# A change to a kernel

A Trainium2 kernel in Tile. Each change is traced through the code before it is run; then its result is given, and at the end why.

## The inputs

From the reference program:

~~~python
D_MODEL = 1024
BATCH = 1
SEQ = 512
DEPTH = 2
N_A_LAYERS = DEPTH // 2
N_B_LAYERS = DEPTH - N_A_LAYERS
PLE_DIM = 256
SSM_DIM = D_MODEL
SSM_GROUP_DIM = 16
SSM_GROUPS = SSM_DIM // SSM_GROUP_DIM
SSM_STATE = 64
SSM_CHUNK = 128
N_HEADS = 8
HEAD_DIM = 64
Q_BLOCK = 128
REL_BUCKETS = 32
REL_MAX_EXACT = REL_BUCKETS // 2
REL_MAX_DIST = 128
D_FF = 2816
CONV_WIDTH = 3
NEG_INF = -1e30
EPS = 1e-6
kernel_name = "yoco_s5_diffattn_convffn_hybrid"
~~~

The reference program's inputs, by name, type and shape:

~~~text
x: float32 [1, 512, 1024]
p: float32 [2, 1, 512, 256]
ssm_norm: float32 [1, 1024]
ssm_w_in: float32 [1, 1024, 1024]
ssm_log_dt: float32 [1, 64]
ssm_lambda_re: float32 [1, 64, 64]
ssm_lambda_im: float32 [1, 64, 64]
ssm_b_re: float32 [1, 64, 64, 16]
ssm_b_im: float32 [1, 64, 64, 16]
ssm_c_re: float32 [1, 64, 16, 64]
ssm_c_im: float32 [1, 64, 16, 64]
ssm_d: float32 [1, 1024]
ssm_w_glu: float32 [1, 1024, 2048]
kv_norm: float32 [1024]
kv_w: float32 [1024, 2048]
k_norm: float32 [64]
attn_norm: float32 [1, 1024]
attn_w_q: float32 [1, 1024, 1024]
q_norm: float32 [1, 64]
lambda_q1: float32 [1, 64]
lambda_k1: float32 [1, 64]
lambda_q2: float32 [1, 64]
lambda_k2: float32 [1, 64]
subln: float32 [1, 128]
attn_w_o: float32 [1, 1024, 1024]
rel_bias: float32 [32, 8]
ffn_norm: float32 [2, 1024]
ffn_w_up: float32 [2, 1024, 5632]
ffn_conv_w: float32 [2, 3, 5632]
ffn_conv_b: float32 [2, 5632]
ffn_w_down: float32 [2, 2816, 1024]
ple_norm: float32 [2, 1024]
ple_w_gate: float32 [2, 1024, 1024]
ple_w_proj: float32 [2, 256, 1024]
~~~

## The kernel

This version passes the check below. Parts that the changes do not touch are left out, as marked.

~~~python
import math
from contextlib import ExitStack, nullcontext
import numpy as np
import concourse.bass as bass
import concourse.tile as tile
from concourse import mybir
from concourse.masks import make_identity
F32 = mybir.dt.float32
F32R = mybir.dt.float32r
BF16 = mybir.dt.bfloat16
AF = mybir.ActivationFunctionType
ALU = mybir.AluOpType
AX = mybir.AxisListType
PSUM = bass.MemoryType.PSUM
P = 128
D = 1024
T = 512
NT = T // P
KD = D // P
DFF = 2816
NF = DFF // P
PLE = 256
EPS = 1e-6
NH = 8
SSM_GROUPS = 64
HD = 64
REL = 32
NEG_INF = -1e30
BANKS = {"mm": 2, "sc": 2, "aux": 2, "tp": 2}
U1 = {0: (0, 1), 1: (2, 3, 4), 2: (5, 6, 7)}
LAM_INIT = 0.8 - 0.6 * math.exp(-0.3)
def two_pi_parts():
    a = math.floor(2 * math.pi * 2 ** 9) / 2 ** 9
    b = math.floor((2 * math.pi - a) * 2 ** 21) / 2 ** 21
    return a, b, 2 * math.pi - a - b
MAGIC = 1.5 * 2.0 ** 23
TWO_PI = two_pi_parts()
LN2 = (math.floor(math.log(2.0) * 2 ** 14) / 2 ** 14, math.log(2.0) - math.floor(math.log(2.0) * 2 ** 14) / 2 ** 14)
PI_LOW = float(np.nextafter(np.float32(math.pi), np.float32(0)))
TURN = float(np.nextafter(np.float32(2 * math.pi), np.float32(0)))
class Trunk:
    def __init__(self, ctx, tc, io):
        self.tc, self.nc, self.io = tc, tc.nc, io
        nc = self.nc
        pool = lambda name, **k: ctx.enter_context(tc.tile_pool(name=name, **k))
# ... lines 46 to 49 left out
        self.ident = self.cpool.tile([P, P], F32, name="ident")
        make_identity(nc, self.ident)
        self.flip = self.cpool.tile([P, P], F32, name="flip")
        self.junk = self.cpool.tile([P, D], BF16, name="junk")
        self.mhalf = self.cpool.tile([P, 16], F32, name="mhalf")
        nc.vector.memset(self.mhalf, -0.5)
        nc.scalar.activation(self.junk[:, :16], self.mhalf, AF.Sin)
        self.cw = self.cpool.tile([P, 2 * NF, 4], F32, name="cw")
        self.neglam = self.cpool.tile([P, 1], F32, name="neglam")
        self.qgain = self.cpool.tile([P, 1], F32, name="qgain")
        self.gains = self.cpool.tile([P, 4, KD], F32, name="gains")
        self.xall = self.cpool.tile([P, NT, D], F32, name="x")
        self.x = [self.xall[:, t, :] for t in range(NT)]
        self.hTh = self.cpool.tile([P, KD, T], F32R, name="hTh")
        self.hTl = self.cpool.tile([P, KD, T], F32R, name="hTl")
        self.nw = self.nb = 0
        self.later, self.turns, self.last = [], [], None
    def bank(self, name, tag=None):
        if tag is None:
            tag = ("mm", "sc")[self.nb % 2]
            self.nb += 1
        return self.psum.tile([P, 512], F32, tag=tag, name=name, bufs=BANKS[tag])
    def stage(self, src):
        st = self.wpool.tile([P, 1024], F32, tag="wst", name=f"wst{self.nw}", bufs=5)
        self.nw += 1
        self.nc.sync.dma_start(st, src)
        return st
    def weight(self, src, g=None):
        return self.split(self.stage(src), g)
    def split(self, st, g=None):
        nc = self.nc
        hi = self.wpool.tile([P, 1024], F32R, tag="whi", name=f"hi_{st.name}")
        lo = self.wpool.tile([P, 1024], F32R, tag="wlo", name=f"lo_{st.name}")
# ... lines 83 to 91 left out
        return hi, lo
    def weights(self, src, g=None):
        return [self.weight(src[k], None if g is None else g[:, 2 * k:2 * k + 2]) for k in range(KD // 2)]
    def mm3(self, out, lhs, rhs, start, stop):
        nc = self.nc
        (ah, al), (bh, bl) = lhs, rhs
        nc.tensor.matmul(out, ah, bh, start=start, stop=False)
        nc.tensor.matmul(out, ah, bl, start=False, stop=False)
        nc.tensor.matmul(out, al, bh, start=False, stop=stop)
    def norm(self, nm):
        nc = self.nc
        g = self.npool.tile([P, D], F32, tag="gain", name=f"g_{nm}")
        nc.sync.dma_start(g, self.io[nm].broadcast_to([P, D]))
        def step(t):
            rs = self.npool.tile([P, 1], F32, tag="rs", name=f"rs_{nm}{t}", bufs=4)
            nc.gpsimd.tensor_tensor(rs, self.mean_square(t, nm), self.mhalf[:, 0:1], ALU.pow)
            xn = self.npool.tile([P, D], F32, tag="xn", name=f"xn_{nm}{t}")
            with self.tc.issue_after(self.turned.ins):
                nc.vector.scalar_tensor_tensor(xn, self.x[t], rs[:, 0:1], g, ALU.mult, ALU.mult)
            self.turns.append(lambda: [self.turn(xn, t, c, nm) for c in range(2)])
        return step
    def flush_turns(self, n=NT):
        todo, self.turns = self.turns[:n], self.turns[n:]
        for f in todo:
            f()
    def mean_square(self, t, nm):
        nc = self.nc
        ss = self.npool.tile([P, 1], F32, tag="ss", name=f"ss_{nm}{t}", bufs=4)
        nc.scalar.activation(self.junk, self.x[t], AF.Square, accum_out=ss)
        ms = self.npool.tile([P, 1], F32, tag="ms", name=f"ms_{nm}{t}", bufs=4)
        nc.vector.tensor_scalar(ms, ss, 1.0 / D, EPS, ALU.mult, ALU.add)
        return ms
    def turn(self, x, t, c, nm, tag="tp"):
        ps = self.bank(f"tp_{nm}{t}_{c}", tag)
        for j in range(4):
            k = 4 * c + j
            self.nc.tensor.transpose(ps[:, j * P:(j + 1) * P], x[:, k * P:(k + 1) * P], self.ident)
        self.split_hT(ps, 4 * c, t)
    def split_hT(self, ps, k, t):
        oh = self.hTh[:, k:k + 4, t * P:(t + 1) * P]
        ol = self.hTl[:, k:k + 4, t * P:(t + 1) * P]
        src = ps.rearrange("p (k t) -> p k t", k=4)
        self.copied = self.nc.scalar.copy(oh, src)
        self.turned = self.nc.vector.tensor_tensor(ol, src, oh.bitcast(F32), ALU.subtract)
    def load_conv(self, i):
        self.nc.sync.dma_start(self.cw, self.io["conv"][i])
    def ffn(self, i, nxt, order=(0, 1), before=None, after=None):
        nc, tc, io = self.nc, self.tc, self.io
        with ExitStack() as ctx:
            fp = ctx.enter_context(tc.tile_pool(name=f"ffn{i}", bufs=2))
            inter = {}
            for a, b in ((0, 12), (12, NF)):
# ... lines 144 to 155 left out
                for f in fs:
# ... lines 157 to 161 left out
                    ps = self.up_banks(i, f)
                    self.up(ps, w, slice(0, T))
                    inter[f] = self.conv_gate(i, f, fp, ps)
                for nb in range(2):
                    last = b == NF and nb == 1
                    n = nxt() if last else None
                    w = [self.weight(io["w_down"][i, nb, k // 2]) for k in range(a, b, 2)]
                    wk = lambda k: [p.rearrange("p (k n) -> p k n", k=2)[:, k % 2, :] for p in w[(k - a) // 2]]
                    po = [self.bank(f"dn{i}_{a}_{nb}_{t}") for t in range(NT)]
                    mid = a + 6 if last else b
                    def down(k, t):
                        self.mm3(po[t], [z[:, t * P:(t + 1) * P] for z in inter[k]], wk(k), k == a, k == b - 1)
# ... lines 174 to 176 left out
                    for t in range(NT):
                        for k in range(mid, b):
                            down(k, t)
                        if last and t:
                            n(t - 1)
                        self.add_x(t, nb, po[t])
# ... lines 183 to 185 left out
    def up_weights(self, i, f):
        return [self.weight(self.io["w_up"][i, f, c]) for c in range(2)]
    def up_banks(self, i, f):
        return [self.bank(f"up{i}_{f}_{s}") for s in range(2)]
    def up(self, ps, w, c, parts=(0, 1)):
        for s in parts:
            for k in range(KD):
                wk = [z.rearrange("p (k s n) -> p k s n", k=4, s=2)[:, k % 4, s, :] for z in w[k // 4]]
                self.mm3(ps[s][:, c], wk, (self.hTh[:, k, c], self.hTl[:, k, c]), k == 0, k == KD - 1)
    def conv_gate(self, i, f, fp, ps):
        nc = self.nc
        acc = []
        for s in range(2):
            n = f + s * NF
            c = fp.tile([P, T], F32, tag=f"acc{s}", name=f"acc{i}_{f}_{s}")
            nc.scalar.activation(c, ps[s], AF.Identity, bias=self.cw[:, n, 3:4], scale=self.cw[:, n, 2:3])
            nc.vector.scalar_tensor_tensor(c[:, 1:], ps[s][:, :T - 1], self.cw[:, n, 1:2], c[:, 1:], ALU.mult, ALU.add)
            nc.vector.scalar_tensor_tensor(c[:, 2:], ps[s][:, :T - 2], self.cw[:, n, 0:1], c[:, 2:], ALU.mult, ALU.add)
            acc.append(c)
        nc.scalar.activation(acc[0], acc[0], AF.Gelu_apprx_tanh)
        nc.vector.tensor_tensor(acc[1], acc[0], acc[1], ALU.mult)
        ih = fp.tile([P, T], F32R, tag="ih", name=f"ih{i}_{f}", bufs=14)
        il = fp.tile([P, T], F32R, tag="il", name=f"il{i}_{f}", bufs=14)
        nc.scalar.copy(ih, acc[1])
        nc.vector.tensor_tensor(il, acc[1], ih.bitcast(F32), ALU.subtract)
        return ih, il
    def ple(self, i, me, nxt=None):
        nc, tc, io = self.nc, self.tc, self.io
        with ExitStack() as ctx:
            pp = ctx.enter_context(tc.tile_pool(name=f"ple{i}", bufs=2))
            pT = self.weight(io["pT"][i])
            pk = lambda k, t: [z.rearrange("p (k t) -> p k t", k=2)[:, k, t * P:(t + 1) * P] for z in pT]
            for nb in range(2):
                n = nxt() if nb and nxt else None
                wp = self.weight(io["w_proj"][i, nb, 0])
                wpk = lambda k: [z.rearrange("p (k n) -> p k n", k=2)[:, k, :] for z in wp]
                w = self.weights(io["w_gate"][i, nb], self.gains[:, 2 + i])
                pg = [self.bank(f"pg{i}_{nb}_{t}") for t in range(NT)]
                early = NT if nxt else NT - 1
                if nb:
                    for t in range(early):
                        self.project_k(pg[t], w, t, 0, KD // 2)
                for t in range(NT):
                    pr = self.bank(f"pr{i}_{nb}_{t}", "aux")
                    for k in range(2):
                        self.mm3(pr, pk(k, t), wpk(k), k == 0, k == 1)
                    s = pp.tile([P, 512], F32, tag="sg", name=f"sg{i}_{nb}_{t}")
                    cols = [slice(0, 512)] if not nb or t < early else [slice(0, 256), slice(256, 512)]
                    for c in cols:
                        if c.start:
                            pg[t] = self.bank(f"pg{i}_{nb}_{t}b", "tp")
                        self.project_k(pg[t], w, t, KD // 2 if nb and t < early else 0, KD, c)
                        if n and t:
                            n(t - 1)
                        nc.scalar.activation(s[:, c], pg[t][:, c], AF.Sigmoid, scale=me.rs[:, t:t + 1])
                        nc.vector.tensor_tensor(s[:, c], pr[:, c], s[:, c], ALU.mult)
                        x = self.x[t][:, nb * 512:(nb + 1) * 512][:, c]
                        nc.vector.tensor_tensor(x, s[:, c], x, ALU.add)
                        if not nxt:
                            nc.sync.dma_start(io["out"][t, :, nb * 512:(nb + 1) * 512][:, c], x)
            if n:
                n(NT - 1)
            return n
    def ssm_load(self, sp):
        nc, io = self.nc, self.io
        xk = io["x"].rearrange("t p d -> (t p) d").rearrange("(k j) d -> k j d", j=4)
        par = sp.tile([P, 158], F32, name="s5", bufs=1)
        self.arena = [self.npool.tile([P, D], F32, tag="gain", name=f"arena{n}") for n in range(2)]
        nc.sync.dma_start(par, io["s5"])
        st = []
        for j in range(4):
            nc.sync.dma_start(self.x[j][:, :512], xk[:, j, :512])
            if j < 2:
                st.append(self.stage(io["w_in"][0, j]))
        for j in range(4):
            nc.sync.dma_start(self.x[j][:, 512:], xk[:, j, 512:])
            if j < 2:
                st.append(self.stage(io["w_in"][0, 2 + j]))
        self.gssm, self.maskS, self.dskip = par[:, :8], par[:, 8:10], par[:, 10:42]
        self.lr, self.li, self.grid, self.log_dt = par[:, 42:74], par[:, 74:106], par[:, 106:126], par[:, 126:]
        return st
    def ssm_params(self, sp):
        nc, io = self.nc, self.io
        n = [0, 0]
        arena, arena2 = self.arena
        def tl(shape=None):
            if shape is None:
                n[1] += 1
                o = 32 * (n[1] - 1)
                if o >= D:
                    assert o < D + 224
                    return arena2[:, o - D:o - D + 32]
                return arena[:, o:o + 32]
            n[0] += 1
            return sp.tile(list(shape), F32, name=f"sp{n[0]}", bufs=1)
        V, A_, S_, M_ = nc.vector, ALU.add, ALU.subtract, ALU.mult
        def tt(a, b, op, o=None):
            o = tl() if o is None else o
            V.tensor_tensor(o, a, b, op)
            return o
        def ts(a, s1, op0, s2=None, op1=None, o=None):
            o = tl() if o is None else o
            if op1 is None:
                V.tensor_scalar(o, a, s1, None, op0)
            else:
                V.tensor_scalar(o, a, s1, s2, op0, op1)
            return o
        lr, li, grid = self.lr, self.li, self.grid
        halfpi = self.halfpi = sp.tile([P, 1], F32, name="halfpi", bufs=1)
        V.memset(halfpi, math.pi / 2)
        itile = sp.tile([P, 32], mybir.dt.int32, name="sp_int", bufs=1)
        dt = self.exp(self.log_dt, tl, itile)
        mag = self.exp(tt(lr, dt, M_), tl, itile)
        th = tt(li, dt, M_)
        t = tl()
        turns = ts(th, 1.0 / (2 * math.pi), M_, MAGIC, A_, t)
# ... lines 302 to 310 left out
        nc.scalar.activation(sn, r, AF.Sin)
        nc.scalar.activation(cs, ab, AF.Sin, bias=halfpi[:, 0:1], scale=-1.0)
        co = self.co = tl((P, 2, 8, 2, 4, 4))
        pw = lambda i, n=1: [co[:, r, :, 1, :, i - 1:i - 1 + n] for r in range(2)]
# ... lines 315 to 317 left out
        def cmul(a, b, o):
            sh = list(o[0].shape)
            a = [z.broadcast_to(sh) for z in a]
            u, v = (z[:, :, :, :sh[3]] for z in cm)
            for k, op in ((0, S_), (1, A_)):
                tt(a[0], b[k], M_, u)
                tt(a[1], b[1 - k], M_, v)
                tt(u, v, op, o[k])
# ... lines 326 to 331 left out
        self.mag4 = tt(m2, m2, M_, tl((P, 32)))
        den = tt(tt(lr, lr, M_), tt(li, li, M_), A_)
        rden = tl()
        V.reciprocal(rden, den)
        fs = lambda i, n: [co[:, r, :, 0, :, i:i + n] for r in range(2)]
        f = first(fs(0, 1))
        am1, ai = ts(a1[0], -1.0, A_, o=by_batch(tl())), a1[1]
        lrb, lib, rdb = (by_batch(z) for z in (lr, li, rden))
        mul = lambda x, y: tt(x, y, M_, by_batch(tl()))
        add = lambda x, y, op: tt(x, y, op, by_batch(tl()))
        tt(add(mul(am1, lrb), mul(ai, lib), A_), rdb, M_, f[0])
        tt(add(mul(ai, lrb), mul(am1, lib), S_), rdb, M_, f[1])
        cmul(fs(0, 1), pw(1, 3), fs(1, 3))
        ph = ts(r, 2.0 / math.pi, M_)
# ... lines 346 to 351 left out
        big = [P, 32, 20]
        g3 = grid.rearrange("p (o n) -> p o n", o=1).broadcast_to(big)
        bc = lambda z: z.rearrange("p (n o) -> p n o", o=1).broadcast_to(big)
        V.tensor_tensor(fr, g3, bc(hi), M_)
        rn = arena2[:, 256:896].rearrange("p (q n) -> p q n", q=32)
        V.tensor_scalar(rn, fr, MAGIC, MAGIC, A_, S_)
        V.tensor_tensor(fr, fr, rn, S_)
        V.tensor_tensor(rn, g3, bc(lo), M_)
        V.tensor_tensor(fr, fr, rn, A_)
        self.frac = fr
        self.toep = [sp.tile([P, 512], F32, name=f"toep{n}", bufs=1) for n in range(2)]
        for t in self.toep:
            nc.gpsimd.memset(t, 0.0)
        self.decay = [sp.tile([P, 512], F32, name=f"decay{n}", bufs=1) for n in range(2)]
        for t in self.decay:
            nc.gpsimd.memset(t.rearrange("p (q k) -> p q k", q=4)[:, :, 0:1], 0.0)
        self.magic = tl((P, 1))
        nc.gpsimd.memset(self.magic, MAGIC)
    def exp(self, x, tl, itile):
        V, A_, S_, M_ = self.nc.vector, ALU.add, ALU.subtract, ALU.mult
# ... lines 372 to 385 left out
    def ssm_tables(self, sp, b):
# ... lines 387 to 389 left out
        s = sp.tile([P, 256], F32, tag="ang", name=f"ang{b}", bufs=1)
        v = s.rearrange("p (q a b) -> p q a b", q=4, a=4)
        a = fr[:, :, :4].rearrange("p q (a o) -> p q a o", o=1).broadcast_to(sh)
        c = fr[:, :, 4:].rearrange("p q (o b) -> p q o b", o=1).broadcast_to(sh)
        nc.vector.tensor_tensor(v, a, c, ALU.add)
        r = sp.tile([P, 256], F32, tag="rnd", name=f"rnd{b}", bufs=1)
        nc.scalar.activation(r, s, AF.Identity, bias=self.magic[:, 0:1])
        nc.vector.scalar_tensor_tensor(s, r, MAGIC, s, ALU.subtract, ALU.subtract)
        tab = sp.tile([P, 3, 4, P], F32, tag="tab", name=f"tab{b}", bufs=2)
        dk = self.decay[b % 2]
        m4 = self.mag4[:, 4 * b:4 * b + 4].rearrange("p (q o) -> p q o", o=1).broadcast_to([P, 4, P - 1])
        nc.gpsimd.tensor_copy(dk.rearrange("p (q k) -> p q k", q=4)[:, :, 1:], m4)
        half = lambda z: z.rearrange("p (q k) -> p q k", q=4)
        for i, sgn in ((0, 1), (2, -1)):
            nc.scalar.activation(tab[:, i, :, 64:], half(s), AF.Sin, scale=-sgn * TURN)
            nc.scalar.activation(mirror(tab[:, i, :, :64]), half(s), AF.Sin, scale=sgn * TURN)
        nc.scalar.activation(r, s, AF.Abs)
        nc.scalar.activation(tab[:, 1, :, 64:], half(r), AF.Sin, bias=self.halfpi[:, 0:1], scale=-TURN)
        nc.scalar.activation(mirror(tab[:, 1, :, :64]), half(r), AF.Sin, bias=self.halfpi[:, 0:1], scale=-TURN)
        return tab, dk
    def cprod(self, sp, m, b):
        V = self.nc.vector
        sh = [P, 8, 4, 16]
        wo = sp.tile([P, 2, 2, 4, 4, 16], F32, tag="wo", name=f"wo{b}", bufs=1)
        o = wo.rearrange("p r s q n c -> p r (s q) n c")
        t = sp.tile(sh, F32, tag="wot", name=f"wot{b}", bufs=1)
        k = [self.co[:, r, b].rearrange("p s q (n o) -> p (s q) n o", o=1).broadcast_to(sh) for r in range(2)]
        mr = [m[:, r].rearrange("p s q (o c) -> p (s q) o c", o=1).broadcast_to(sh) for r in range(2)]
        V.tensor_tensor(o[:, 0], k[0], mr[0], ALU.mult)
        V.tensor_tensor(t, k[1], mr[1], ALU.mult)
        V.tensor_tensor(o[:, 0], o[:, 0], t, ALU.subtract)
        t = sp.tile(sh, F32, tag="wot", name=f"wot2_{b}", bufs=1)
        V.tensor_tensor(o[:, 1], k[0], mr[1], ALU.mult)
        V.tensor_tensor(t, k[1], mr[0], ALU.mult)
        V.scalar_tensor_tensor(o[:, 1, :4], o[:, 1, :4], -1.0, t[:, :4], ALU.mult, ALU.subtract)
        V.tensor_tensor(o[:, 1, 4:], o[:, 1, 4:], t[:, 4:], ALU.add)
        return wo
    def pad(self, dst, src):
        for g in range(2):
            d = dst[:, :, :, g, :].rearrange("p (r q) n c -> p r q n c", r=2)
            self.nc.scalar.activation(d, src, AF.Copy, scale=self.maskS[:, g:g + 1])
    def ssm_coefs(self, sp, b):
        bc = sp.tile([P, 2, 2, 4, 16], F32, tag="bc", name=f"bc{b}", bufs=2)
        self.nc.sync.dma_start(bc, self.io["s5_bc"][b])
        return bc, self.cprod(sp, bc, b)
    def ssm_prep(self, sp, b, coefs):
        nc = self.nc
        bc, wo = coefs
        wp = sp.tile([P, 8, 4, 2, 16], F32, tag="wp", name=f"wp{b}", bufs=1)
        self.pad(wp, wo[:, :, 0])
        op = sp.tile([P, 8, 5, 2, 16], F32, tag="op", name=f"op{b}", bufs=2)
        self.pad(op[:, :, 1:], wo[:, :, 1])
        self.pad(op[:, :, 0:1], bc[:, :, 1].rearrange("p r q (o c) -> p r q o c", o=1))
        op = op.rearrange("p (r q) n g c -> p r q (n g c)", r=2)
        wp = wp.rearrange("p (r q) n g c -> p r q (n g c)", r=2)
        ctrl = sp.tile([P, 2, 512], F32, tag="ctrl", name=f"ctrl{b}", bufs=2)
        for r in range(2):
            ps = self.bank(f"ct{b}_{r}", "tp")
            for q in range(4):
                nc.tensor.transpose(ps[:, q * P:(q + 1) * P], wp[:, r, q, :], self.ident)
            nc.scalar.copy(ctrl[:, r, :], ps)
        return ctrl, wp, op
    def ssm_toep(self, sp, b, wp, op):
        nc = self.nc
        ps = self.bank(f"toep{b}", "tp")
        for q in range(4):
            for r in range(2):
                nc.tensor.matmul(ps[:32, q * P:(q + 1) * P], wp[:, r, q, 0:32], op[:, r, q, 0:128],
                                 start=(r == 0), stop=(r == 1))
        toep = self.toep[b % 2]
        tv = toep.rearrange("p (q n) -> p q n", q=4)
        pv = ps.rearrange("p (q n) -> p q n", q=4)
        dm = sp.tile([32, 4, 32], F32, tag="dm", name=f"dm{b}", bufs=1)
        nc.gpsimd.tensor_tensor(dm, self.ident[:32, :32].rearrange("p (o c) -> p o c", o=1).broadcast_to([32, 4, 32]),
                                self.dskip[:32, 4 * b:4 * b + 4].rearrange("p (q o) -> p q o", o=1).broadcast_to([32, 4, 32]),
                                ALU.mult)
        nc.scalar.copy(tv[96:, :, 32:], pv[:32, :, 32:])
        nc.vector.tensor_tensor(tv[96:, :, :32], pv[:32, :, :32], dm, ALU.add)
        for j in range(1, 4):
            nc.scalar.copy(tv[96 - 32 * j:P - 32 * j, :, 32 * j:], tv[96:, :, :P - 32 * j])
        return toep
    def ssm_turn_u(self, sp, b, U):
        nc = self.nc
        ps = self.bank(f"ut{b}", "tp")
        for q in range(4):
            nc.tensor.transpose(ps[:, q * P:(q + 1) * P], U[:, (4 * b + q) * P:(4 * b + q + 1) * P], self.ident)
        uc = sp.tile([P, 512], F32, tag="uc", name=f"uc{b}", bufs=2)
        nc.scalar.copy(uc, ps)
        return uc
    def ssm_inputs(self, b, uc, ctrl):
        v = [self.bank(f"v{b}_{r}", "aux") for r in range(2)]
        for r in range(2):
            for q in range(4):
                c = slice(q * P, (q + 1) * P)
                self.nc.tensor.matmul(v[r][:, c], ctrl[:, r, c], uc[:, c], start=True, stop=True)
        return v
    def ssm_states(self, sp, b, v, tab):
        nc, V = self.nc, self.nc.vector
        tab, dk = tab
        za = self.npool.tile([P, 2, 512], F32, tag="xn", name=f"za{b}")
        zb = self.npool.tile([P, 2, 512], F32, tag="xn", name=f"zb{b}")
        xs = self.npool.tile([P, 2, 512], F32, tag="gain", name=f"xs{b}")
        k4 = lambda z: z.rearrange("p r (q k) -> p r q k", q=4)
        new = lambda z: k4(z)[:, :, :, 1:]
        sh = [P, 2, 4, P - 1]
        both = lambda z, k: z.rearrange("p (r q k) -> p r q k", r=1, q=4)[:, :, :, k].broadcast_to(sh)
        pair = lambda i, d: bass.AP(tab.tensor, tab.offset + i * 512, [list(tab.ap[0]), [d * 512, 2], [P, 4], [1, P - 1]])
        for z in (za, zb, xs):
            nc.gpsimd.memset(k4(z)[:, :, :, 0:1], 0.0)
        old, now = slice(0, P - 1), slice(1, P)
        V.tensor_tensor(new(za), both(v[0], old), pair(1, -1), ALU.mult)
        V.tensor_tensor(new(zb), both(v[1], old), pair(2, -1), ALU.mult)
        V.tensor_tensor(za, za, zb, ALU.add)
        for r in range(2):
            V.tensor_tensor_scan(zb[:, r], dk, za[:, r], 0.0, ALU.mult, ALU.add)
        V.tensor_tensor(new(xs), both(zb[:, 0], now), pair(1, 1), ALU.mult)
        V.tensor_tensor(new(za), both(zb[:, 1], now), pair(0, 1), ALU.mult)
        V.tensor_tensor(xs, xs, za, ALU.add)
        return xs
    def ssm_out(self, sp, b, op, toep, uc, xs):
        nc = self.nc
        y = self.bank(f"y{b}", "tp")
        for q in range(4):
            c = slice(q * P, (q + 1) * P)
            nc.tensor.matmul(y[:, c], uc[:, c], toep[:, c], start=True, stop=False)
            for r in range(2):
                nc.tensor.matmul(y[:, c], xs[:, r, c], op[:, r, q, 32:], start=False, stop=r == 1)
        g = sp.tile([P, 4, 4, 32], F32, tag="g", name=f"g{b}", bufs=2)
        nc.scalar.activation(g.rearrange("p i q e -> p q i e"), y.rearrange("p (q i e) -> p q i e", q=4, i=4),
                             AF.Gelu_apprx_tanh)
        return g
    def ssm_turn(self, b, g):
        nc, V = self.nc, self.nc.vector
        ps = self.bank(f"gt{b}", "tp")
        for i in range(4):
            nc.tensor.transpose(ps[:, i * P:(i + 1) * P], g[:, i].rearrange("p q e -> p (q e)"), self.ident)
        oh = self.hTh[:, b, :].rearrange("p (k i) -> p k i", i=4)
        ol = self.hTl[:, b, :].rearrange("p (k i) -> p k i", i=4)
        src = ps.rearrange("p (i k) -> p k i", i=4)
        nc.scalar.copy(oh, src)
        V.tensor_tensor(ol, src, oh.bitcast(F32), ALU.subtract)
    def ssm(self, nxt):
        nc, tc, io = self.nc, self.tc, self.io
        with ExitStack() as ctx:
            sp = ctx.enter_context(tc.tile_pool(name="ssm", bufs=1))
            st = self.ssm_load(sp)
            n, copied = Raw(self, "ssm"), []
            u0 = Accumulate(self, io["w_in"][0], "u0")
            for c in range(2):
                for j in range(4):
                    self.turn(self.x[j], j, c, "ssm", ("tp", "aux")[j % 2])
                    if c == 0:
                        copied.append(self.copied)
                for k in range(4):
                    if k % 2 == 0:
                        i = 2 * c + k // 2
                        u0.w.append(self.split(st[i], self.gssm[:, 2 * i:2 * i + 2]))
                    u0.step(4 * c + k)
                if c == 0:
                    self.ssm_params(sp)
            for j in range(4):
                with tc.issue_after(copied[j].ins):
                    n.scale(j)
            U = self.xall.rearrange("p a b -> p (a b)")
            Uv = U.rearrange("p (q j e) -> p q j e", j=4, e=32)
            def done(nb):
                def f(j, ps):
                    nc.scalar.activation(Uv[:, nb * 16:(nb + 1) * 16, 3 - j, :], ps.rearrange("p (q e) -> p q e", e=32),
                                         AF.Copy, scale=n.rs[:, j:j + 1])
                return f
            for j in range(4):
                done(0)(j, u0.ps[j])
            gv = Accumulate(self, io["w_glu"][0], "gv0")
            u1 = Accumulate(self, io["w_in"][1], "u1", g=self.gssm)
            tab, coefs, prep, toep, uc, ins, xs, gs = ({} for _ in range(8))
            on = lambda n: 0 <= n < 8
            for b in range(-2, 11):
                if on(b + 1):
                    prep[b + 1] = self.ssm_prep(sp, b + 1, coefs[b + 1])
                if on(b):
                    xs[b] = self.ssm_states(sp, b, ins[b], tab[b])
                if on(b + 1):
                    uc[b + 1] = self.ssm_turn_u(sp, b + 1, U)
                    toep[b + 1] = self.ssm_toep(sp, b + 1, *prep[b + 1][1:])
                if on(b - 3):
                    gv.step(b - 3)
                if on(b - 1):
                    self.ssm_turn(b - 1, gs[b - 1])
                if on(b + 1):
                    ins[b + 1] = self.ssm_inputs(b + 1, uc[b + 1], prep[b + 1][0])
                if on(b):
                    gs[b] = self.ssm_out(sp, b, prep[b][2], toep[b], uc[b], xs[b])
                if on(b + 2):
                    tab[b + 2] = self.ssm_tables(sp, b + 2)
# ... lines 584 to 588 left out
                if on(b + 2):
                    coefs[b + 2] = self.ssm_coefs(sp, b + 2)
            self.load_x()
            self.load_conv(0)
            for nb in range(2):
                val = {}
                def keep(t, ps):
                    if t % 2 == 0:
                        val[t // 2] = sp.tile([P, 2, 512], F32, tag="ctrl", name=f"val{nb}_{t}", bufs=2)
                    nc.scalar.copy(val[t // 2][:, t % 2], ps)
                def gate(t, ps):
                    s = sp.tile([P, 512], F32, tag="g", name=f"gate{nb}_{t}", bufs=2)
                    nc.scalar.activation(s, ps, AF.Sigmoid)
                    nc.vector.tensor_tensor(s, s, val[t // 2][:, t % 2], ALU.mult)
                    self.add_x(t, nb, s)
# ... lines 604 to 606 left out
                else:
                    self.project(io["w_glu"][nb], f"gv{nb}", False, keep)
                self.project(io["w_glu"][nb + 2], f"gg{nb}", True, gate, nxt=nxt if nb else None, split=KD // 2 - 2 * nb)
    def load_tables(self):
        nc, io = self.nc, self.io
        a = self.tab = self.npool.tile([P, D], F32, tag="xn", name="tables_in")
        nc.vector.memset(a[:REL + 1, 640:640 + NH], NEG_INF)
        nc.sync.dma_start(a[:REL, 640:640 + NH], io["rel_bias"])
        nc.sync.dma_start(a[:REL + 1, :640], io["onehot"])
        nc.sync.dma_start(a[:, 704:704 + 4 * HD], io["lam"].broadcast_to([P, 4 * HD]))
        nc.sync.dma_start(a[:, 960:962], io["qk_norm"])
        nc.sync.dma_start(self.gains, io["gains"])
        nc.sync.dma_start(self.flip, io["flip"])
    def tables(self):
        nc, io, V = self.nc, self.io, self.nc.vector
        a = self.tab
        b = self.npool.tile([P, D], F32, tag="xn", name="tables_out")
# ... lines 624 to 628 left out
        self.rel = nc.dram_tensor("rel_scratch", (NH, 640), F32).ap()
# ... lines 630 to 638 left out
        V.scalar_tensor_tensor(self.qgain, qk[:, 0:1], HD ** -0.5, qk[:, 1:2], ALU.mult, ALU.mult)
    def strip(self, dst):
        src = bass.AP(self.rel.tensor, self.rel.offset, [[1, P], [640, NH], [1, T]])
        self.nc.scalar.dma_start(dst, src)
    def rhs(self, w, k):
        return [z.rearrange("p (k n) -> p k n", k=2)[:, k % 2, :] for z in w[k // 2]]
    def hT(self, k, t):
        c = slice(t * P, (t + 1) * P)
        return self.hTh[:, k, c], self.hTl[:, k, c]
    def project(self, src, nm, by_tokens, done, gain=None, nxt=None, split=KD // 2):
        n = nxt() if nxt else None
        w = self.weights(src, gain)
# ... lines 651 to 669 left out
    def flush(self, keep=0):
        n = len(self.later) - keep
        todo, self.later = self.later[:n], self.later[n:]
        for f in todo:
            f()
    def behind(self):
        return self.tc.issue_after(self.last.ins) if self.last else nullcontext()
    def project_t(self, w, nm, t, tag=None):
        ps = self.bank(f"{nm}_{t}", tag)
        self.project_k(ps, w, t, 0, KD)
        return ps
    def project_k(self, ps, w, t, k0, k1, c=slice(0, 512)):
        for k in range(k0, k1):
            self.mm3(ps[:, c], self.hT(k, t), [z[:, c] for z in self.rhs(w, k)], k == 0, k == KD - 1)
    def head_norm(self, ps, nb, t, dst, ap, nm, scale, ident, me):
        nc = self.nc
        v3 = lambda z: z.rearrange("p (a d) -> p a d", d=HD)
        kn = ap.tile([P, 512], F32, tag="tmp", name=f"{nm}n{nb}_{t}", bufs=3)
        nc.scalar.activation(kn, ps, AF.Square)
        ss = ap.tile([P, 8], F32, tag="ss", name=f"{nm}s{nb}_{t}", bufs=4)
        nc.vector.tensor_reduce(ss, v3(kn), AX.X, ALU.add)
        nc.vector.tensor_scalar(ss, ss, 1.0 / HD, me.em[:, t:t + 1], ALU.mult, ALU.add)
        rs = ap.tile([P, 8, 1], F32, tag="rs", name=f"{nm}r{nb}_{t}", bufs=4)
        nc.gpsimd.tensor_tensor(rs[:, :, 0], ss, self.mhalf[:, :8], ALU.pow)
        def rest():
            with self.behind():
                nc.vector.tensor_tensor(v3(kn), v3(ps), rs.broadcast_to([P, 8, HD]), ALU.mult)
            tp = self.bank(f"{nm}t{nb}_{t}", "tp")
            for j in range(4):
                nc.tensor.transpose(tp[:, j * P:(j + 1) * P], kn[:, j * P:(j + 1) * P], ident)
            out = dst[:, 4 * nb:4 * nb + 4, t * P:(t + 1) * P]
            src = tp.rearrange("p (h t) -> p h t", h=4)
            if scale is None:
                nc.scalar.copy(out, src)
            else:
                nc.scalar.activation(out, src, AF.Copy, scale=scale)
        self.later.append(rest)
    def attention(self, me, nxt):
        nc, tc, io = self.nc, self.tc, self.io
        with ExitStack() as ctx:
            ap = ctx.enter_context(tc.tile_pool(name="attn", bufs=1))
            strip = ap.tile([P, NH, T], F32, name="strip")
            kT = ap.tile([P, NH, T], F32, name="kT")
            qT = ap.tile([P, NH, T], F32, name="qT")
            v = ap.tile([P, NT, NH * 2 * HD], F32, name="v")
            sg = ap.tile([P, P], F32, name="sublng")
            c = (qT, kT, v, strip, sg, ap)
            def block(nm, src, g, done):
                w = self.weights(src, g)
                tag = None if nm[-1] == "0" else "mm"
                def unit(t):
                    ps = self.project_t(w, nm, t, tag)
                    self.flush(tag is None)
                    done(t, ps)
                return unit
            def keys(n):
                return block(f"k{n}", io["kv_w"][n], self.gains[:, 0], lambda t, ps: self.head_norm(ps, n, t, kT, ap, "k", None, self.ident, me))
            def values(n):
                def done(t, ps):
                    nc.scalar.activation(v[:, t, n * 512:(n + 1) * 512], ps, AF.Copy, scale=me.rs[:, t:t + 1])
                return block(f"v{n}", io["kv_w"][2 + n], self.gains[:, 0], done)
            def queries(n):
                return block(f"q{n}", io["w_q"][n], self.gains[:, 1],
                             lambda t, ps: self.head_norm(ps, n, t, qT, ap, "q", self.qgain[:, 0:1], self.flip, me))
# ... lines 734 to 740 left out
            def units(b, ts=range(NT)):
                u = []
                def unit(t):
                    if not u:
                        u.append(b(1))
                    u[0](t)
                return [lambda t=t: unit(t) for t in ts]
# ... lines 748 to 752 left out
            def turn():
                wo.extend(self.weights(io["w_o"][0]))
                self.load_conv(1)
                for qb in reversed(range(NT)):
                    self.turn_out(0, qb, v)
            def out(qb):
                return [] if qb < 2 else [lambda: self.turn_out(1, qb, v),
                                           lambda: self.add_x(qb, 0, self.project_t(wo, "wo0", qb, "mm"))]
# ... lines 761 to 778 left out
    def heads(self, hb, c, first, todo, done, lag=3):
        work = [(qb, i) for qb in reversed(range(NT)) for i in range(4)]
        rate = len(todo) / sum(qb + 1 for qb, i in work)
        due, st, norm, more = 0.0, [], None, []
        for n in range(len(work) + lag):
            if n < len(work):
                qb, i = work[n]
                if i == 0:
                    po = self.bank(f"o{qb}_{hb}", "aux")
                    r0 = c[-1].tile([P, 4], F32, tag="r0", name=f"r0_{qb}_{hb}", bufs=2)
# ... lines 789 to 809 left out
    def scores(self, qb, h, r0, c):
# ... lines 811 to 814 left out
        s = self.npool.tile([P, 2, T], F32, tag=("xn", "gain")[h % 2], name=f"s{nm}")
        mx = ap.tile([P, 2], F32, tag="mx", name=f"mx{nm}", bufs=4)
        sm = ap.tile([P, 2], F32, tag="sm", name=f"sm{nm}", bufs=4)
# ... lines 818 to 825 left out
        r1 = ap.tile([P, 2], F32, tag="r1", name=f"r1{nm}", bufs=4)
# ... lines 827 to 831 left out
    def values(self, qb, h, po, s, c):
        nc = self.nc
        v, ap = c[2], c[-1]
        w = (qb + 1) * P
        pt = self.bank(f"pt{qb}_{h}", "tp")
        for k in range(qb + 1):
            nc.tensor.transpose(pt[:, k * P:(k + 1) * P], s[:, k * P:(k + 1) * P], self.ident)
        aT = ap.tile([P, 512], F32, tag="tmp", name=f"aT{qb}_{h}", bufs=3)
        nc.scalar.copy(aT[:, :w], pt[:, :w])
        for k in range(qb + 1):
            nc.tensor.matmul(po, aT[:, k * P:(k + 1) * P], v[:, k, h * P:(h + 1) * P], start=(k == 0), stop=(k == qb))
    def sub_norm(self, qb, hb, po, r0, c):
        nc = self.nc
        v, sg, ap = c[2], c[4], c[5]
        sq = ap.tile([P, 4], F32, tag="osq", name=f"osq{qb}_{hb}", bufs=2)
        for i in range(4):
            nc.scalar.activation(self.junk[:, i * P:(i + 1) * P], po[:, i * P:(i + 1) * P], AF.Square,
                                 scale=r0[:, i:i + 1], accum_out=sq[:, i:i + 1])
        nc.vector.tensor_scalar(sq, sq, 1.0 / P, EPS, ALU.mult, ALU.add)
        rs = ap.tile([P, 4], F32, tag="ors", name=f"ors{qb}_{hb}", bufs=2)
        nc.gpsimd.tensor_tensor(rs, sq, self.mhalf[:, :4], ALU.pow)
        def rest():
            with self.behind():
                nc.vector.tensor_tensor(rs, rs, r0, ALU.mult)
            for i in range(4):
                nc.vector.scalar_tensor_tensor(v[:, qb, (4 * hb + i) * P:(4 * hb + i + 1) * P], po[:, i * P:(i + 1) * P],
                                               rs[:, i:i + 1], sg, ALU.mult, ALU.mult)
        return rest
    def turn_out(self, hb, qb, v):
        tp = self.bank(f"ot{qb}_{hb}", "tp")
        for i in range(4):
            self.nc.tensor.transpose(tp[:, i * P:(i + 1) * P], v[:, qb, (4 * hb + i) * P:(4 * hb + i + 1) * P], self.flip)
        self.split_hT(tp, 4 * hb, qb)
    def add_x(self, t, nb, ps):
        xs = self.x[t][:, nb * 512:(nb + 1) * 512]
        self.nc.vector.tensor_tensor(xs, ps, xs, ALU.add)
    def load_x(self, ts=range(NT)):
        for t in ts:
            self.nc.sync.dma_start(self.x[t], self.io["x"][t])
def mirror(z):
    ap = [list(d) for d in z.ap]
    n = ap[-1][1]
    ap[-1][0] *= -1
    return bass.AP(z.tensor, z.offset + n - 1, ap)
class Raw:
    def __init__(self, k, nm):
        self.k, self.nm = k, nm
        self.rs, self.em = (k.npool.tile([P, NT], F32, tag=n, name=f"{n}_{nm}") for n in ("rsx", "em"))
    def __call__(self, t):
        for c in range(2):
            self.k.turn(self.k.x[t], t, c, self.nm)
        self.scale(t)
    def scale(self, t):
        k = self.k
        ms = k.mean_square(t, self.nm)
        k.nc.gpsimd.tensor_tensor(self.rs[:, t:t + 1], ms, k.mhalf[:, 0:1], ALU.pow)
        k.nc.vector.tensor_scalar(self.em[:, t:t + 1], ms, EPS, None, ALU.mult)
class Accumulate:
    def __init__(self, k, src, nm, w=None, g=None):
        self.k, self.src, self.nm, self.w, self.g = k, src, nm, w or [], g
        self.ps = None
    def step(self, k):
        if self.ps is None:
            self.ps = [self.k.bank(f"{self.nm}_{t}") for t in range(NT)]
        if k // 2 >= len(self.w):
            self.w.append(self.k.weight(self.src[k // 2], None if self.g is None else self.g[:, k:k + 2]))
        for t in range(NT):
            self.k.mm3(self.ps[t], self.k.hT(k, t), self.k.rhs(self.w, k), k == 0, k == KD - 1)
def onehot():
    n = np.arange(T)
    f = np.float32
    big = np.maximum(n, REL // 2).astype(f)
    large = REL // 2 + (np.log(big / f(REL // 2)) / f(math.log(8.0)) * f(REL // 2)).astype(np.int32)
    bucket = np.where(n < REL // 2, n, np.minimum(large, REL - 1))
    o = np.zeros((REL + 1, 640), f)
    for m in range(640):
        o[bucket[511 - m] if m <= 511 else REL, m] = 1.0
    return o
def pack(inp):
    a = {k: np.asarray(v) for k, v in inp.items()}
    c = np.ascontiguousarray
    def rhs(w):
        k, n = w.shape[-2:]
        w = w.reshape(w.shape[:-2] + (k // 256, 2, 128, n // 512, 512))
        r = w.ndim - 5
        return c(w.transpose(*range(r), r + 3, r + 0, r + 2, r + 1, r + 4)).reshape(w.shape[:r] + (n // 512, k // 256, 128, 1024))
    L = a["ffn_w_up"].shape[0]
    o = {"x": c(a["x"].reshape(NT, P, D))}
    up = a["ffn_w_up"].reshape(L, 2, 4, P, 2, NF, P)
    o["w_up"] = c(up.transpose(0, 5, 1, 3, 2, 4, 6)).reshape(L, NF, 2, P, 1024)
    o["w_down"] = rhs(a["ffn_w_down"])
    o["w_gate"] = rhs(a["ple_w_gate"])
    o["w_proj"] = rhs(a["ple_w_proj"])
    cw = np.concatenate([a["ffn_conv_w"], a["ffn_conv_b"][:, None]], 1).reshape(L, 4, 2 * NF, P)
    o["conv"] = c(cw.transpose(0, 3, 2, 1))
    o["pT"] = c(a["p"].reshape(L, T, 2, P).transpose(0, 3, 2, 1)).reshape(L, P, 1024)
    for i in range(L):
        o[f"ffn_g{i}"] = a["ffn_norm"][i:i + 1]
    st = lambda n: a[n][0].reshape(32, 2, 64).transpose(1, 2, 0).reshape(P, 32)
    grid = np.tile(np.concatenate([16 * np.arange(4), np.arange(16) + 0.5]).astype(np.float32), (P, 1))
    mask = (np.arange(P)[:, None] // 64 == np.arange(2)[None]).astype(np.float32)
    dsk = np.tile(a["ssm_d"][0].reshape(32, 32).T, (4, 1))
    cols = lambda g: g.reshape(KD, P).T
    dt = np.repeat(a["ssm_log_dt"][0].reshape(32, 2).T, 64, axis=0)
    o["s5"] = np.concatenate([cols(a["ssm_norm"]), mask, dsk, st("ssm_lambda_re"), st("ssm_lambda_im"), grid, dt], 1)
    bm = lambda n: a[n][0].reshape(32, 2, 64, 16).transpose(1, 2, 0, 3).reshape(P, 8, 4, 16)
    cm = lambda n: a[n][0].reshape(32, 2, 16, 64).transpose(1, 3, 0, 2).reshape(P, 8, 4, 16)
    bc = np.stack([bm("ssm_b_re"), cm("ssm_c_re"), bm("ssm_b_im"), cm("ssm_c_im")], 0)
    o["s5_bc"] = c(bc.transpose(2, 1, 0, 3, 4)).reshape(8, P, 2, 2, 4, 16)
    o["w_in"] = rhs(a["ssm_w_in"][0])
    o["w_glu"] = rhs(a["ssm_w_glu"][0])
    o["kv_w"] = rhs(a["kv_w"])
    o["w_q"] = rhs(a["attn_w_q"][0])
    o["w_o"] = rhs(a["attn_w_o"][0])
    o["gains"] = c(np.stack([cols(g) for g in (a["kv_norm"], a["attn_norm"], *a["ple_norm"])], 1))
    o["subln"] = a["subln"]
    o["lam"] = np.concatenate([a[n] for n in ("lambda_q1", "lambda_k1", "lambda_q2", "lambda_k2")], 1)
    o["qk_norm"] = c(np.stack([np.tile(a["q_norm"][0], 2), np.tile(a["k_norm"], 2)], 1))
    o["rel_bias"] = a["rel_bias"]
    o["onehot"] = onehot()
    o["flip"] = np.eye(P, dtype=np.float32)[::-1]
    return o
def trunk(tc, io):
    with ExitStack() as ctx:
        k = Trunk(ctx, tc, io)
        k.ssm(lambda: k.norm("ffn_g0"))
        n = k.ffn(0, lambda: Raw(k, "ple0"), before=k.load_tables, after=k.tables)
        n = k.ple(0, n, lambda: Raw(k, "kvq"))
        k.attention(n, lambda: k.norm("ffn_g1"))
        n = k.ffn(1, lambda: Raw(k, "ple1"), order=(1, 0))
        k.ple(1, n)
def kernel(**inputs):
    import concourse.bacc as bacc
    from concourse.bass_utils import run_bass_kernel_spmd
    nc = bacc.Bacc("TRN2", target_bir_lowering=False, num_devices=1)
    arrays, io = {}, {}
    for name, a in pack(inputs).items():
        a = np.ascontiguousarray(a)
        arrays[f"in_{name}"] = a
        io[name] = nc.dram_tensor(f"in_{name}", a.shape, mybir.dt.from_np(a.dtype), kind="ExternalInput").ap()
    io["out"] = nc.dram_tensor("out_0", (NT, P, D), F32, kind="ExternalOutput").ap()
# ... lines 973 to 977 left out
~~~

## The check

Each version is built for the chip and then run in the instruction-level simulator with its race detector on. The run must end, and the outputs must be finite and agree with the reference within bounds. A version can fail by a data race, a semaphore race, a deadlock, NaN or inf, wrong values, a read of memory that it has not written, or a refusal by the build. The simulator fills memory that was never written with NaN and refuses most reads of bytes that still belong to an earlier tile. Tile gives a tile its slot at its first write; tiles of one tag take their slots in the order in which the code first writes them, while other ready work may be reordered; a deadlock over slots is found when the kernel is built.

## Change 1, to the kernel above

~~~diff
--- before.py
+++ after.py
@@ -249,7 +249,7 @@
     def ssm_load(self, sp):
         nc, io = self.nc, self.io
         xk = io["x"].rearrange("t p d -> (t p) d").rearrange("(k j) d -> k j d", j=4)
-        par = sp.tile([P, 158], F32, name="s5", bufs=1)
+        par = sp.tile([P, 160], F32, name="s5", bufs=1)
         self.arena = [self.npool.tile([P, D], F32, tag="gain", name=f"arena{n}") for n in range(2)]
         nc.sync.dma_start(par, io["s5"])
         st = []
@@ -262,7 +262,8 @@
             if j < 2:
                 st.append(self.stage(io["w_in"][0, 2 + j]))
         self.gssm, self.maskS, self.dskip = par[:, :8], par[:, 8:10], par[:, 10:42]
-        self.lr, self.li, self.grid, self.log_dt = par[:, 42:74], par[:, 74:106], par[:, 106:126], par[:, 126:]
+        self.lr, self.li, self.grid, self.log_dt = par[:, 42:74], par[:, 74:106], par[:, 106:126], par[:, 126:158]
+        self.mask32 = par[:32, 158:]
         return st
     def ssm_params(self, sp):
         nc, io = self.nc, self.io
@@ -410,8 +411,8 @@
     def cprod(self, sp, m, b):
         V = self.nc.vector
         sh = [P, 8, 4, 16]
-        wo = sp.tile([P, 2, 2, 4, 4, 16], F32, tag="wo", name=f"wo{b}", bufs=1)
-        o = wo.rearrange("p r s q n c -> p r (s q) n c")
+        wo = sp.tile([P, 2, 2, 4, 5, 16], F32, tag="wo", name=f"wo{b}", bufs=3)
+        o = wo.rearrange("p r s q n c -> p r (s q) n c")[:, :, :, 1:, :]
         t = sp.tile(sh, F32, tag="wot", name=f"wot{b}", bufs=1)
         k = [self.co[:, r, b].rearrange("p s q (n o) -> p (s q) n o", o=1).broadcast_to(sh) for r in range(2)]
         mr = [m[:, r].rearrange("p s q (o c) -> p (s q) o c", o=1).broadcast_to(sh) for r in range(2)]
@@ -423,50 +424,44 @@
         V.tensor_tensor(t, k[1], mr[0], ALU.mult)
         V.scalar_tensor_tensor(o[:, 1, :4], o[:, 1, :4], -1.0, t[:, :4], ALU.mult, ALU.subtract)
         V.tensor_tensor(o[:, 1, 4:], o[:, 1, 4:], t[:, 4:], ALU.add)
+        self.nc.gpsimd.tensor_copy(wo[:, :, 1, :, 0, :], m[:, :, 1])
         return wo
-    def pad(self, dst, src):
-        for g in range(2):
-            d = dst[:, :, :, g, :].rearrange("p (r q) n c -> p r q n c", r=2)
-            self.nc.scalar.activation(d, src, AF.Copy, scale=self.maskS[:, g:g + 1])
     def ssm_coefs(self, sp, b):
         bc = sp.tile([P, 2, 2, 4, 16], F32, tag="bc", name=f"bc{b}", bufs=2)
         self.nc.sync.dma_start(bc, self.io["s5_bc"][b])
-        return bc, self.cprod(sp, bc, b)
-    def ssm_prep(self, sp, b, coefs):
-        nc = self.nc
-        bc, wo = coefs
-        wp = sp.tile([P, 8, 4, 2, 16], F32, tag="wp", name=f"wp{b}", bufs=1)
-        self.pad(wp, wo[:, :, 0])
-        op = sp.tile([P, 8, 5, 2, 16], F32, tag="op", name=f"op{b}", bufs=2)
-        self.pad(op[:, :, 1:], wo[:, :, 1])
-        self.pad(op[:, :, 0:1], bc[:, :, 1].rearrange("p r q (o c) -> p r q o c", o=1))
-        op = op.rearrange("p (r q) n g c -> p r q (n g c)", r=2)
-        wp = wp.rearrange("p (r q) n g c -> p r q (n g c)", r=2)
+        return self.cprod(sp, bc, b)
+    def ssm_prep(self, sp, b, wo):
+        nc = self.nc
+        wp = sp.tile([P, 2, 4, 4, 2, 16], F32, tag="wp", name=f"wp{b}", bufs=1)
+        for g in range(2):
+            nc.scalar.activation(wp[:, :, :, :, g, :], wo[:, :, 0, :, 1:, :], AF.Copy, scale=self.maskS[:, g:g + 1])
+        wp = wp.rearrange("p r q n g c -> p r q (n g c)")
         ctrl = sp.tile([P, 2, 512], F32, tag="ctrl", name=f"ctrl{b}", bufs=2)
         for r in range(2):
             ps = self.bank(f"ct{b}_{r}", "tp")
             for q in range(4):
                 nc.tensor.transpose(ps[:, q * P:(q + 1) * P], wp[:, r, q, :], self.ident)
             nc.scalar.copy(ctrl[:, r, :], ps)
-        return ctrl, wp, op
-    def ssm_toep(self, sp, b, wp, op):
+        return ctrl, wp, wo
+    def ssm_toep(self, sp, b, wp, wo):
         nc = self.nc
         ps = self.bank(f"toep{b}", "tp")
         for q in range(4):
             for r in range(2):
-                nc.tensor.matmul(ps[:32, q * P:(q + 1) * P], wp[:, r, q, 0:32], op[:, r, q, 0:128],
-                                 start=(r == 0), stop=(r == 1))
+                nc.tensor.matmul(ps[:32, q * 64:(q + 1) * 64], wp[:, r, q, 0:32],
+                                 wo[:, r, 1, q, :4, :].rearrange("p n c -> p (n c)"), start=(r == 0), stop=(r == 1))
         toep = self.toep[b % 2]
-        tv = toep.rearrange("p (q n) -> p q n", q=4)
-        pv = ps.rearrange("p (q n) -> p q n", q=4)
-        dm = sp.tile([32, 4, 32], F32, tag="dm", name=f"dm{b}", bufs=1)
-        nc.gpsimd.tensor_tensor(dm, self.ident[:32, :32].rearrange("p (o c) -> p o c", o=1).broadcast_to([32, 4, 32]),
-                                self.dskip[:32, 4 * b:4 * b + 4].rearrange("p (q o) -> p q o", o=1).broadcast_to([32, 4, 32]),
+        tv = toep.rearrange("p (q g n) -> p q g n", q=4, g=2)
+        dm = sp.tile([P, 4, 32], F32, tag="dm", name=f"dm{b}", bufs=1)[96:]
+        nc.gpsimd.tensor_tensor(dm, self.ident[96:, 96:].rearrange("p (o c) -> p o c", o=1).broadcast_to([32, 4, 32]),
+                                self.dskip[96:, 4 * b:4 * b + 4].rearrange("p (q o) -> p q o", o=1).broadcast_to([32, 4, 32]),
                                 ALU.mult)
-        nc.scalar.copy(tv[96:, :, 32:], pv[:32, :, 32:])
-        nc.vector.tensor_tensor(tv[96:, :, :32], pv[:32, :, :32], dm, ALU.add)
+        for g in range(2):
+            nc.scalar.activation(tv[96:, :, g, :], ps[:32, :256].rearrange("p (q n) -> p q n", q=4), AF.Copy,
+                                 scale=self.mask32[:, g:g + 1])
+        nc.vector.tensor_tensor(tv[96:, :, :, :16], tv[96:, :, :, :16], dm.rearrange("p q (g c) -> p q g c", g=2), ALU.add)
         for j in range(1, 4):
-            nc.scalar.copy(tv[96 - 32 * j:P - 32 * j, :, 32 * j:], tv[96:, :, :P - 32 * j])
+            nc.scalar.copy(tv[96 - 32 * j:P - 32 * j, :, :, 16 * j:], tv[96:, :, :, :64 - 16 * j])
         return toep
     def ssm_turn_u(self, sp, b, U):
         nc = self.nc
@@ -504,18 +499,22 @@
             V.tensor_tensor_scan(zb[:, r], dk, za[:, r], 0.0, ALU.mult, ALU.add)
         V.tensor_tensor(new(xs), both(zb[:, 0], now), pair(1, 1), ALU.mult)
         V.tensor_tensor(new(za), both(zb[:, 1], now), pair(0, 1), ALU.mult)
-        V.tensor_tensor(xs, xs, za, ALU.add)
-        return xs
-    def ssm_out(self, sp, b, op, toep, uc, xs):
+        return xs, za
+    def ssm_out(self, sp, b, wo, toep, uc, xs):
         nc = self.nc
         y = self.bank(f"y{b}", "tp")
         for q in range(4):
             c = slice(q * P, (q + 1) * P)
             nc.tensor.matmul(y[:, c], uc[:, c], toep[:, c], start=True, stop=False)
-            for r in range(2):
-                nc.tensor.matmul(y[:, c], xs[:, r, c], op[:, r, q, 32:], start=False, stop=r == 1)
+            for z in xs:
+                for r in range(2):
+                    for g in range(2):
+                        h = slice(64 * g, 64 * g + 64)
+                        nc.tensor.matmul(y[:, q * P + 64 * g:q * P + 64 * g + 64], z[h, r, c],
+                                         wo[h, r, 1, q, 1:, :].rearrange("p n c -> p (n c)"), start=False,
+                                         stop=r == 1 and z is xs[-1])
         g = sp.tile([P, 4, 4, 32], F32, tag="g", name=f"g{b}", bufs=2)
-        nc.scalar.activation(g.rearrange("p i q e -> p q i e"), y.rearrange("p (q i e) -> p q i e", q=4, i=4),
+        nc.scalar.activation(g.rearrange("p i q (g c) -> p (q g) i c", g=2), y.rearrange("p (q i c) -> p q i c", q=8, i=4),
                              AF.Gelu_apprx_tanh)
         return g
     def ssm_turn(self, b, g):
@@ -930,10 +929,11 @@
     st = lambda n: a[n][0].reshape(32, 2, 64).transpose(1, 2, 0).reshape(P, 32)
     grid = np.tile(np.concatenate([16 * np.arange(4), np.arange(16) + 0.5]).astype(np.float32), (P, 1))
     mask = (np.arange(P)[:, None] // 64 == np.arange(2)[None]).astype(np.float32)
+    mask32 = (np.arange(P)[:, None] // 16 % 2 == np.arange(2)[None]).astype(np.float32)
     dsk = np.tile(a["ssm_d"][0].reshape(32, 32).T, (4, 1))
     cols = lambda g: g.reshape(KD, P).T
     dt = np.repeat(a["ssm_log_dt"][0].reshape(32, 2).T, 64, axis=0)
-    o["s5"] = np.concatenate([cols(a["ssm_norm"]), mask, dsk, st("ssm_lambda_re"), st("ssm_lambda_im"), grid, dt], 1)
+    o["s5"] = np.concatenate([cols(a["ssm_norm"]), mask, dsk, st("ssm_lambda_re"), st("ssm_lambda_im"), grid, dt, mask32], 1)
     bm = lambda n: a[n][0].reshape(32, 2, 64, 16).transpose(1, 2, 0, 3).reshape(P, 8, 4, 16)
     cm = lambda n: a[n][0].reshape(32, 2, 16, 64).transpose(1, 3, 0, 2).reshape(P, 8, 4, 16)
     bc = np.stack([bm("ssm_b_re"), cm("ssm_c_re"), bm("ssm_b_im"), cm("ssm_c_im")], 0)
~~~

### Trace

1. The hunks, in order.
- `ssm_load`: `par` goes from 158 to 160 columns, `log_dt` is bounded to `126:158`, and `mask32 = par[:32, 158:]` is new.
- `cprod`: `wo` becomes `[P,2,2,4,5,16]` with `bufs=3`, `o` covers n = 1..4, and a GpSimd copy fills `wo[:, :, 1, :, 0, :]`.
- `pad` is removed and `ssm_coefs` returns `wo` alone.
- `ssm_prep`: tag `op` is gone, and `wp` is filled by two 5-dim activations from `wo[:, :, 0, :, 1:, :]`.
- `ssm_toep`: matmuls are 64 columns wide into a `tp` bank, `dm` moves to partitions 96..127, two masked activations fill `toep`, the add runs in SBUF, and the shifts are 16·j.
- `ssm_states`: the last add is dropped and `xs, za` is returned (tags `gain`, `xn`).
- `ssm_out`: one K=128 matmul and eight K=64 matmuls per q go into the `tp` bank `y`, with new views for the Gelu.
- `pack`: `mask32` is appended to `s5`.

2. Widths. The `s5` array has 8+2+32+32+32+20+32+2 = 160 columns, which equals the tile. `log_dt` keeps its 32 columns.

3. Who writes `wo`? The vector ops write n = 1..4 for all r, s and q. The GpSimd copy writes n = 0 for s = 1 only, from `m[:, :, 1]`, shape [P,2,4,16] on both sides, both in SBUF. The bytes at s = 0, n = 0 are never written. The readers are `wo[:, :, 0, :, 1:, :]`, `wo[:, r, 1, q, :4, :]` and `wo[h, r, 1, q, 1:, :]`. None touches s = 0, n = 0, so no unwritten byte is read. The merge `(s q)` has strides 320 and 80 with q = 4, so it is a legal merge.

4. Slots of `wo`. `coefs[b+2]` is written at the end of trip b. `wo0` is written at b = -2, `wo1` at b = -1, `wo2` at b = 0, and `wo3` at the end of b = 1. `wo0` is last read by `ssm_out(0)` in trip 0, so `wo3` finds a released slot. At b = 5, `wo7` takes the slot of `wo4`, last read in trip 4. Three slots suffice.

Space per partition: `wo` goes from 1024 B to 3·1280·… in elements, that is from 256·4·… Counted properly, the old tile is 2·2·4·4·16 = 1024 elements = 4096 B, and the new one is 1280 elements = 5120 B, times 3 = 15360 B. The removed `op` was 8·5·2·16·4 = 5120 B times 2 = 10240 B. The net growth is 15360 − 4096 − 10240 = 1024 B. The pools in `__init__` are left out, so no total can be formed.

5. Slots of `za` and `zb` (tag `xn`). `za` now lives until `ssm_out(b)` on TensorE. The value of `bufs` for `npool` is left out. `ssm_out(b)` depends on `toep[b]`, `uc[b]` and a `tp` bank, none of which needs `za{b+1}`. In program order `ssm_out(b)` comes before `ssm_states(b+1)`. The longer life delays the next memset and forms no cycle. Column k = 0 of both `xs` and `za` is zero: both are memset, and `za + zb` adds zero to zero there.

6. Operand shapes in `ssm_prep`. The output `wp[:, :, :, :, g, :]` has free dims r, q, n, c with strides 512, 128, 32, 1, which collapse to two. The input `wo[:, :, 0, :, 1:, :]` has r stride 640, q stride 80, and (n c) contiguous over 64. Element by element the pair is r, q, n, c. The input reduces to three free dims and the output to two. The old `pad` wrote a view of the same rank. The Trainium skill, "SBUF — State Buffer", speaks of a 4-D tensor layout for operands, so both fit.

7. Values of `toep`. `wp[:, r, q, 0:32]` is n = 0, with columns (g', c') masked by partition half. The product against unmasked `wo` gives, in row (g', c'), the sum over the partitions of group g' only. Columns are (n c), 64 per q, at `ps[:32, q*64:(q+1)*64]`. Each group of two matmuls closes before the next `start=True`. `mask32` on rows 0..31 is `p // 16 % 2 == g`, so the block (g' ≠ g) becomes zero. The layout of `toep` is now (q g n c). The diagonal `dm` at row (g', c') has column g·16 + c, and it is added at n = 0, `tv[96:, :, :, :16]`. Both SBUF inputs of that add start at partition 96. The shifts for j = 1, 2, 3 write rows 64..95, 32..63 and 0..31 from column 16, 32 and 48, and the rest keeps the memset zeros. `dskip` is tiled four times, so rows 96..127 equal rows 0..31. The arithmetic matches the old one. The scale pointer starts at partition 0 like the PSUM input, while the output starts at 96, as the old copy did.

8. The Gelu views. `y` columns are (q g i c), read as `q=8, i=4`, leaving c = 16. The output view is `"p i q (g c) -> p (q g) i c"`, with q stride 32 and g stride 16, which merge. Shapes are [P,8,4,16] on both sides.

9. Accumulation bits in `y`. For q = 0 the first matmul has `start=True` and writes columns 0..127 on all 128 partitions, setting their bits. The eight that follow add into columns 0..63 or 64..127. For q = 1 the `start=True` clears the bank's bits after q = 0 is complete. The sum over z, r and the half g equals the old sum over `xs + za` against masked `op`. The `stop` flag is set twice per q, at z = `za`, r = 1, for g = 0 and g = 1, on disjoint columns.

10. Do the K=64 matmuls collide in the bank? With `h = slice(64 * g, 64 * g + 64)`, the operands `z[h, r, c]` and `wo[h, ...]` start at partition 0 for g = 0 and at 64 for g = 1. The Trainium skill, "TensorE: Matmul & The Clock Gate", states that the operands' start partition picks the row tile, and that matmuls in distinct row groups run concurrently. The innermost loop is over g, so consecutive TensorE instructions alternate between row tile 0 and row tile 64. For q = 0 they write `y[:, 0:64]` and then `y[:, 64:128]`. Both lie in the one tile `y`, 512 fp32 columns, a single 2 KiB bank, and both cover all 128 partitions, so all four quadrants. The Trainium skill, "PSUM — Partial Sum Buffer", states that different row tiles may not access one bank at once, that software has to synchronise them, and that such writes raised the collision error from four fp32 columns up. Here there are 64 columns. Disjoint columns do not help, since the rule goes by bank and quadrant. Tile gives two TensorE instructions queue order only, which does not cover row tiles. No printed line puts a wait between the g = 0 and g = 1 matmuls. The conflict arises at b = 0, q = 0, z = `xs`, r = 0, and again in every pair after.

11. Weighing. Steps 2 to 9 found no unwritten read, no slot cycle and no wrong index. The growth of 1 KiB in SBUF is a possible refusal that cannot be summed. The bank conflict of step 10 is present on every schedule, from the first call of `ssm_out`. The forecast is a failure by a PSUM bank conflict between the two row tiles writing `y`.

Verdict before the run: it fails with a data race (chance of passing: 22 in 100).

### Result

The version failed with a data race.

~~~text
PsumBankConflict: PSUM bank conflict (core 0): PE WRITE(y0_588) and the earlier PE WRITE(y0_588) both use PSUM bank 0, partitions 0-31, and nothing orders them: the earlier instruction is PE instruction #199 and engine PE is only synchronized with PE instructions through #176. PSUM collision: two Tensor Engine matmuls from different row tiles (stationary operands at SBUF partitions 0 and 64, tiling mode 64x128) write the same PSUM bank quadrant (partitions 0-127 and 0-127) without ordering. The PE array runs different row tiles of one tiling mode concurrently; on trn2 this is NRT error 1004 (PSUM_COLLISION) at 4 or more fp32 columns per matmul and silently wrong sums at 1-2 columns.
Prior Instruction I-590 :  PE Matmult wait:S[DVE_49]>=146 out=[dt.float32@y0_588_set:[[512, 128], [1, 64]]] in=[dt.float32@wo0_437_set+336:[[1280, 64], [1, 64]], dt.float32@xs0_543_set:[[1024, 64], [1, 128]]] start_tensor_calc=False stop_tensor_calc=False tile_size=(64, 128) tile_position=(0, 0) 
Current Instruction I-591 :  PE Matmult out=[dt.float32@y0_588_set+64:[[512, 128], [1, 64]]] in=[dt.float32@wo0_437_set+82256:[[1280, 64], [1, 64]], dt.float32@xs0_543_set+65536:[[1024, 64], [1, 128]]] start_tensor_calc=False stop_tensor_calc=False tile_size=(64, 128) tile_position=(64, 0) 
~~~

## Trying a fix

Step 10 found this: I-590 at tile_position (0, 0) and I-591 at (64, 0) are its g = 0 and g = 1 writes to `y0_588` at q = 0. Queue order cannot separate row tiles; each half needs its own bank, including its half of the `toep` product.

~~~diff
--- before.py
+++ after.py
@@ -503,18 +503,21 @@
     def ssm_out(self, sp, b, wo, toep, uc, xs):
         nc = self.nc
-        y = self.bank(f"y{b}", "tp")
+        y = [self.bank(f"y{b}_{g}", "tp") for g in range(2)]
         for q in range(4):
             c = slice(q * P, (q + 1) * P)
-            nc.tensor.matmul(y[:, c], uc[:, c], toep[:, c], start=True, stop=False)
+            o = slice(64 * q, 64 * q + 64)
+            for g in range(2):
+                nc.tensor.matmul(y[g][:, o], uc[:, c], toep[:, q * P + 64 * g:q * P + 64 * g + 64], start=True, stop=False)
             for z in xs:
                 for r in range(2):
                     for g in range(2):
                         h = slice(64 * g, 64 * g + 64)
-                        nc.tensor.matmul(y[:, q * P + 64 * g:q * P + 64 * g + 64], z[h, r, c],
+                        nc.tensor.matmul(y[g][:, o], z[h, r, c],
                                          wo[h, r, 1, q, 1:, :].rearrange("p n c -> p (n c)"), start=False,
                                          stop=r == 1 and z is xs[-1])
         g = sp.tile([P, 4, 4, 32], F32, tag="g", name=f"g{b}", bufs=2)
-        nc.scalar.activation(g.rearrange("p i q (g c) -> p (q g) i c", g=2), y.rearrange("p (q i c) -> p q i c", q=8, i=4),
-                             AF.Gelu_apprx_tanh)
+        gh = g.rearrange("p i q (h c) -> p h q i c", h=2)
+        for h in range(2):
+            nc.scalar.activation(gh[:, h], y[h][:, :256].rearrange("p (q i c) -> p q i c", q=4, i=4), AF.Gelu_apprx_tanh)
         return g
     def ssm_turn(self, b, g):
~~~

Of the K=64 matmuls, row tile 0 now writes only `y[0]` and row tile 64 only `y[1]`, in two live banks. Each q closes before the next `start=True` in its bank, and the Gelu reads 256 columns of each. The pair needs both `tp` slots; earlier `tp` tiles drain without it, so no cycle appears. Remaining risks are full-array matmuls beside row tile 64 in one bank, and a later fault hidden by this first `ssm_out`. A pass is likely. Chance of passing: 84 in 100.

The patched version passed the check.

The run confirms separate banks for the two row tiles: no bank conflict, race or slot deadlock remains, and the values agree. The patched version was not run on a chip. It cures the fault and keeps the unmasked K=64 matmuls. It gives up the spare `tp` bank while `y` is live, and issues eight Toeplitz matmuls of 64 columns for four of 128 and two Gelu activations for one.

## Why change 1 failed

The deciding rule comes from the PSUM page cited in step 10: row tiles are kept apart by bank and quadrant, and the ordering is left to software. Before the change, the matmuls into `y` all had K=128 and used the whole array, so there were no two row tiles and queue order sufficed. On a chip, by the skill page and the message, 64 columns per matmul would raise `PSUM_COLLISION`, status 1004 (not run).

The trace in hindsight. Step 10 decided it. Step 4 opens its space count with a false figure, 1024 B for the old `wo`, which is 1024 elements or 4096 B, and corrects it in its next sentence. The space doubt of steps 4 and 11 is settled, since the build succeeded. The `xn` slot question of step 5 rested on the left-out `bufs` of `npool`; the build found no cycle. The patched version keeps the lines of steps 3, 6 and 7.

To carry over. When matmuls of one tiling mode run on different row tiles, such as K=64 matmuls whose operands start at partitions 0 and 64, check whether they write the same PSUM bank and quadrant. Disjoint columns and queue order do not protect them; give each row tile its own PSUM tile, or order the writes with a wait.
